# A change to a kernel

A Trainium2 kernel in Tile. Each change is traced through the code before it is run; then its result is given, and at the end why.

## The inputs

From the reference program:

~~~python
D_MODEL = 1024
BATCH = 1
SEQ = 512
DEPTH = 1
GRID_W = 64
CTX_LEN = 256
N_HEADS = 4
D_KEY = D_MODEL // 2
D_VAL = D_MODEL
HEAD_K = D_KEY // N_HEADS
HEAD_V = D_VAL // N_HEADS
DECAY_RANK = 16
DECAY_TAU = 16.0
CHUNK = 64
D_CONV = D_MODEL
CONV_W = 3
D_FF = ((-(-8 * D_MODEL // 3)) + 255) // 256 * 256
EPS = 1e-6
IN_SPLITS = (D_KEY, D_KEY, D_VAL, D_VAL, 2 * DECAY_RANK, D_CONV, D_CONV, D_CONV, D_MODEL, D_MODEL)
N_IN = sum(IN_SPLITS)
kernel_name = "hybrid_gla_shortconv_dit_block"
_drawn_inputs = setup_inputs
def setup_inputs(seed: int = 0) -> dict:
    key = jax.random.key(seed)
    ks = jax.random.split(key, 20)
    nrm = lambda k, shape, s: jax.random.normal(k, shape, jnp.float32) * s
    return {
        "x": nrm(ks[0], (BATCH, SEQ, D_MODEL), 1.0),
        "c": nrm(ks[1], (BATCH, D_MODEL), 1.0),
        "ctx": nrm(ks[2], (BATCH, CTX_LEN, D_MODEL), 1.0),
        "c_ctx": nrm(ks[3], (D_MODEL,), 1.0),
        "w_ada": nrm(ks[4], (DEPTH, D_MODEL, 6 * D_MODEL), 0.5 * D_MODEL ** -0.5),
        "b_ada": nrm(ks[5], (DEPTH, 6 * D_MODEL), 0.01),
        "g_mix": 1.0 + nrm(ks[6], (DEPTH, D_MODEL), 0.02),
        "w_in": nrm(ks[7], (DEPTH, D_MODEL, N_IN), D_MODEL ** -0.5),
        "w_dec_up": nrm(ks[8], (DEPTH, 2, DECAY_RANK, D_KEY), DECAY_RANK ** -0.5),
        "b_dec": nrm(ks[9], (DEPTH, 2, D_KEY), 0.1),
        "g_head": 1.0 + nrm(ks[10], (DEPTH, HEAD_V), 0.02),
        "w_gla_out": nrm(ks[11], (DEPTH, D_VAL, D_MODEL), D_VAL ** -0.5),
        "w_conv": nrm(ks[12], (DEPTH, CONV_W, D_CONV), CONV_W ** -0.5),
        "w_conv_out": nrm(ks[13], (DEPTH, D_CONV, D_MODEL), D_CONV ** -0.5),
        "w_mix_out": nrm(ks[14], (DEPTH, D_MODEL, D_MODEL), D_MODEL ** -0.5),
        "g_ffn": 1.0 + nrm(ks[15], (DEPTH, D_MODEL), 0.02),
        "w_ffn_in": nrm(ks[16], (DEPTH, D_MODEL, 2 * D_FF), D_MODEL ** -0.5),
        "w_ffn_out": nrm(ks[17], (DEPTH, D_FF, D_MODEL), D_FF ** -0.5),
        "g_final": 1.0 + nrm(ks[18], (D_MODEL,), 0.02),
    }
def setup_inputs(seed=0):
    import zlib
    import numpy as np
    out = dict(_drawn_inputs(seed))
    spreads = {}
    factors = {'ctx': 14.554,
     'c_ctx': 22.611,
     'b_ada': 4.45,
     'g_mix': 6.622,
     'w_dec_up': 3.214,
     'b_dec': 64.0,
     'g_head': 176.717,
     'g_ffn': 64.0,
     'g_final': 23.818}
    for name, (base, spread) in spreads.items():
        noise = np.random.default_rng([zlib.crc32(name.encode()), seed]).standard_normal(out[name].shape)
        drawn = base * np.exp(spread * noise) if base else spread * noise
        out[name] = __import__('jax').numpy.asarray(drawn.astype(out[name].dtype))
    for name, factor in factors.items():
        out[name] = (out[name] * factor).astype(out[name].dtype)
    return out
~~~

## The kernel

This version passes the check below. Parts that the changes do not touch are left out, as marked.

~~~python
from contextlib import ExitStack
import concourse.bass as bass
import concourse.tile as tile
from concourse import mybir
from concourse._compat import with_exitstack
from concourse.masks import make_identity
F32 = mybir.dt.float32
F32R = mybir.dt.float32r
BF16 = mybir.dt.bfloat16
U8 = mybir.dt.uint8
AF = mybir.ActivationFunctionType
ALU = mybir.AluOpType
PSUM = bass.MemoryType.PSUM
P = 128
D = 1024
KT = D // P
T = 512
TC = 256
NT = T // P
NC_ = TC // P
H = 4
HV = 256
CH = 64
DFF = 2816
FT = DFF // P
EPS = 1e-6
INV_TAU = 1.0 / 16.0
QSCALE = 128.0 ** -0.5
ORDER0 = "5 B 7 B 9 B 4 B 14 B 1 F0 5 B 1 kt0 1 A 4 F1 kv0 4 kt1 1 A 1 A 2 kv1 3 A 3 o 8 A 13 ot"
ORDER = "10 B 1 B 2 B 6 B 9 B 4 B F0 17 kt0 F1 A 2 kv0 2 kt1 11 kv1 A A 1 A A 2 o 33 ot"
ORDER3 = "3 B 4 B 3 B 12 B 4 B B 9 F1 F0 11 kt0 5 kv0 2 kt1 11 kv1 13 o 10 ot"
CQ, CK, CV, CG, CD = 0, 512, 1024, 2048, 3072
CCB, CCC, CCH, CGA, CGB = 3104, 4128, 5152, 6176, 7200
R_GM, R_GF, R_BA, R_GH, R_BD, R_WC, R_N = 0, 8, 16, 64, 66, 74, 98
@with_exitstack
def hybrid_block(ctx: ExitStack, tc: tile.TileContext, x, c, ctxt, c_ctx, w_ada, b_ada, g_mix, w_in,
# ... lines 37 to 42 left out
    cst = ctx.enter_context(tc.tile_pool(name="cst", bufs=1))
    wp = ctx.enter_context(tc.tile_pool(name="wp", bufs=3))
    up = ctx.enter_context(tc.tile_pool(name="up", bufs=1))
    sm = ctx.enter_context(tc.tile_pool(name="sm", bufs=4))
    ps = ctx.enter_context(tc.tile_pool(name="ps", bufs=8, space=PSUM))
    NU = 10
    NX = 29
    G3 = 4
    def u2(name, dt=F32, shape=(P, 512)):
        return up.tile(list(shape), dt, tag="u2", name=name, bufs=NU)
    def uv(name, dt=F32, shape=(P, 512)):
        return up.tile(list(shape), dt, tag="uv", name=name, bufs=6)
    def hbig(name):
        t = [up.tile([P, 4, T], F32R, tag="hb", name=f"{name}{i}", bufs=4) for i in range(4)]
        return t[:2], t[2:]
    def uh(name, dt=F32, shape=(P, 512)):
        return up.tile(list(shape), dt, tag="uh", name=name, bufs=8)
    def uo(name, dt=F32, shape=(P, 512)):
        return up.tile(list(shape), dt, tag="uo", name=name, bufs=8)
    def ux(name, dt=F32, shape=(P, 512)):
        return ep.tile(list(shape), dt, tag="ux", name=name, bufs=NX)
    def bank(name, shape=(P, 512)):
        return ps.tile(list(shape), F32, tag="ps", name=name, bufs=3)
    def gbank(name, shape=(P, 512)):
        return ps.tile(list(shape), F32, tag="pg", name=name, bufs=5)
    pinned = [False]
    def pin(ins):
        if pinned[0]:
            tc.keep_in_program_order(ins)
    class Pinned:
        def __init__(self, engine):
            self.engine = engine
        def __getattr__(self, op):
            return lambda *a, **k: pin(getattr(self.engine, op)(*a, **k))
    act_, dve = Pinned(nc.scalar), Pinned(nc.vector)
    def f32(ap):
        return ap.bitcast(F32)
    def split(src, hi, lo):
        act_.copy(hi, src)
        dve.tensor_sub(lo, src, f32(hi))
    def raw_unit(src, name):
        a, b = src.shape[0] // P, src.shape[1]
        r = wp.tile([P, a, b], F32, tag="raw", name=f"r_{name}", bufs=4)
        nc.sync.dma_start(r, src.rearrange("(a p) b -> p a b", p=P))
        return r
    def split_raw(r, name):
        shp = list(r.shape)
        hi = wp.tile(shp, F32R, tag="whi", name=f"h_{name}", bufs=4)
        lo = wp.tile(shp, F32R, tag="wlo", name=f"l_{name}", bufs=4)
        split(r, hi, lo)
        return hi, lo
    class Slab:
        def __init__(self, w, c0, n, name, k0=0, k1=KT):
            per = 1024 // n
            self.u = []
            for k in range(k0, k1, per):
                e = min(k + per, k1)
                hl = split_raw(raw_unit(w[k * P:e * P, c0:c0 + n], f"{name}_{k}"), f"{name}_{k}")
                self.u += [(hl, i) for i in range(e - k)]
            self.k0 = k0
        def at(self, k, cs):
            (hi, lo), i = self.u[k - self.k0]
            return hi[:, i, cs], lo[:, i, cs]
    pe_pinned = [False]
    def pe_pin(ins):
        if pinned[0] or pe_pinned[0]:
            tc.keep_in_program_order(ins)
    def mm(*a, **k):
        pe_pin(nc.tensor.matmul(*a, **k))
    def tr(*a):
        pe_pin(nc.tensor.transpose(*a))
    def mm3(o, a, b, start, stop):
        mm(o, a[0], b[0], start=start, stop=False)
        mm(o, a[0], b[1], start=False, stop=False)
        mm(o, a[1], b[0], start=False, stop=stop)
    def rstd_of(ss, n, width, name):
        r = sm.tile([P, n], F32, tag=f"rs{n}", name=f"rs_{name}")
        act_.activation(r, ss, AF.Sqrt, bias=eps, scale=1.0 / width)
        dve.reciprocal(r, r)
        return r
    c_rows = cst.tile([16, P], F32, name="c_rows")
    nc.sync.dma_start(c_rows[0:8, :], c.rearrange("o (r f) -> (o r) f", f=P))
    nc.sync.dma_start(c_rows[8:16, :], c_ctx.rearrange("(r f) -> r f", f=P))
    ident = cst.tile([P, P], F32, name="ident")
    make_identity(nc, ident)
    vrow = u2("vrow")
    vec = cst.tile([P, R_N], F32, name="vec")
    for r0, src in ((R_GM, g_mix), (R_GF, g_ffn), (R_BA, b_ada), (R_GH, g_head)):
        n = src.shape[1] // P
        nc.gpsimd.dma_start(vrow[r0:r0 + n, :P], src.rearrange("o (r f) -> (o r) f", f=P))
    nc.gpsimd.dma_start(vrow[R_BD:R_BD + 8, :P], b_dec[0].rearrange("d (r f) -> (d r) f", f=P))
    nc.gpsimd.dma_start(vrow[R_WC:R_WC + 24, :P], w_conv[0].rearrange("d (r f) -> (d r) f", f=P))
    eps = cst.tile([P, 1], F32, name="eps")
    nc.vector.memset(eps, EPS)
    ones = cst.tile([P, P], F32R, name="ones")
    smask = cst.tile([P, TC + T], BF16, name="smask")
    nc.vector.memset(smask, 1.0)
    nc.vector.memset(smask.rearrange("p (n c) -> p n c", c=CH)[:, :, 0:1], 0.0)
    zeros = cst.tile([P, T], BF16, name="zeros")
    nc.vector.memset(zeros, 0.0)
    masks = []
    for d in range(2):
# ... lines 145 to 152 left out
        mk = cst.tile([P, NT, P], U8, name=f"mask{d}")
        for s_ in range(NT):
            nc.vector.tensor_copy(mk[:, s_, :], m[:, :P])
        masks.append(mk)
    TP = []
    for d in range(2):
        t = cst.tile([P, NT, P], F32, name=f"TP{d}")
        nc.vector.memset(t, 0.0)
        TP.append(t)
    cps = bank("cps")
    nc.tensor.transpose(cps[:, :16], c_rows, ident[:16, :16])
    c2 = cst.tile([P, 16], F32, name="c2")
    silu_c = nc.scalar.activation(c2, cps[:, :16], AF.Silu)
    c2v = c2.rearrange("p (s k) -> p k s", s=2)
    hp = tc.alloc_tile_pool(name="hp", bufs=1)
    cw = hp.tile([P, KT, 32], F32, name="cw")
    nc.vector.memset(cw, 0.0)
    nc.vector.tensor_copy(cw[:, :, 0:2], c2v)
    sel = hp.tile([P, 2], F32, name="sel")
    nc.vector.tensor_add(sel, ident[:, 0:2], ident[:, 32:34])
    nc.vector.tensor_add(sel, sel, ident[:, 64:66])
    nc.vector.tensor_add(sel, sel, ident[:, 96:98])
    xsT = hp.tile([P, KT, T], F32, name="xsT")
    def token_load(i):
        if i < NT:
            xt = hp.tile([P, D], F32, tag="xt", name=f"xt{i}", bufs=4)
            nc.sync.dma_start(xt, x[i * P:(i + 1) * P, :])
        else:
            xt = wp.tile([P, D], F32, tag="raw", name=f"xt{i}", bufs=4)
            nc.sync.dma_start(xt, ctxt[(i - NT) * P:(i - NT + 1) * P, :])
        return xt
    def tokens(i, xt, dst, j):
        junk = u2(f"junk{i}", BF16, (P, D))
        ss = sm.tile([P, 1], F32, tag="ss", name=f"ss{i}")
        nc.scalar.activation(junk, xt, AF.Square, accum_out=ss)
        r = rstd_of(ss, 1, D, f"x{i}")
        nc.vector.tensor_scalar_mul(xt, xt, r)
        for hh_ in range(2):
            tp = gbank(f"xtp{i}_{hh_}", (P, 4, P))
            for k in range(4):
                tr(tp[:, k, :], xt[:, (hh_ * 4 + k) * P:(hh_ * 4 + k + 1) * P], ident)
            if hh_ == 0:
                nc.scalar.copy(dst[0][:, :, j * P:(j + 1) * P], tp)
            else:
                nc.vector.tensor_copy(dst[1][:, :, j * P:(j + 1) * P], tp)
    modT = cst.tile([P, KT, 2, 2], F32, name="modT")
    gs = cst.tile([P, KT, 2], F32, name="gs")
    def ada_load(p_):
        us = []
        for u_ in range(4):
            if u_ % 2 == 0:
                t = wp.tile([P, 2, 2, 256], F32, tag="raw", name=f"wa{p_}{u_}", bufs=4)
            else:
                t = hp.tile([P, 2, 2, 256], F32, tag="wa", name=f"wa{p_}{u_}", bufs=4)
            for a in range(2):
                k = 2 * u_ + a
                nc.sync.dma_start(t[:, a], w_ada[k * P:(k + 1) * P, :2 * D].rearrange("p (s f) -> p s f", s=2)[:, :, p_ * 256:(p_ + 1) * 256])
            us.append(t)
        return us
    def ada_rows(p_, us):
        rows = gbank(f"ada{p_}")
        for k in range(KT):
            g_ = 32 * (k % 4)
            mm(rows[g_:g_ + 32, :], cw[:, k, :], us[k // 2][:, k % 2].rearrange("p s f -> p (s f)"), start=k < 4, stop=k >= 4)
        rsb = u2(f"adar{p_}")
        nc.vector.tensor_copy(rsb, rows)
        return rsb
    hhi, hlo = hbig("h")
    h = [(hhi[k // 4][:, k % 4, :], hlo[k // 4][:, k % 4, :]) for k in range(KT)]
    hc = []
    def mod_split(src, f, j, hi, lo):
        g_, sh = gs[:, f, j:j + 1], modT[:, f, 0, j:j + 1]
        nc.scalar.activation(hi, src, AF.Identity, scale=g_, bias=sh)
        nc.vector.tensor_scalar(src, src, g_, sh, ALU.mult, ALU.add)
        nc.vector.tensor_sub(lo, src, f32(hi))
    def modulate(p_, rsb):
        cp = gbank(f"adac{p_}")
        for f_ in range(2):
            for s_ in range(2):
                o0 = (f_ * 2 + s_) * 2
                mm(cp[:, o0:o0 + 2], rsb[:, s_ * 256 + f_ * P:s_ * 256 + (f_ + 1) * P], sel, start=True, stop=True)
        fs = slice(2 * p_, 2 * p_ + 2)
        ba = vec[:, R_BA:R_BA + 2 * KT].rearrange("p (s f) -> p f s", s=2)
        nc.vector.tensor_tensor(modT[:, fs], cp[:, 0:8].rearrange("p (f s c) -> p f s c", f=2, s=2),
                                ba[:, fs, :].unsqueeze(3).broadcast_to([P, 2, 2, 2]), ALU.add)
        nc.vector.scalar_tensor_tensor(gs[:, fs, :], modT[:, fs, 1, :], 1.0,
                                       vec[:, R_GM + 2 * p_:R_GM + 2 * p_ + 2].unsqueeze(2).broadcast_to([P, 2, 2]), ALU.add, ALU.mult)
        for f in (2 * p_, 2 * p_ + 1):
            mod_split(xsT[:, f, :], f, 0, *h[f])
    def wdu_load():
        wraw = u2("wraw")
        whi_ = u2("wdhi", F32R)
        for d in range(2):
            for r in range(4):
                nc.gpsimd.dma_start(wraw[d * 64 + r * 16:d * 64 + r * 16 + 16, :], w_dec_up[0, d])
        nc.vector.tensor_copy(whi_, wraw)
        for d in range(2):
            a = d * 64
            nc.vector.tensor_copy(wdu[a:a + 32, :], f32(whi_)[a:a + 32, :])
            nc.vector.tensor_sub(wdu[a + 32:a + 64, :], wraw[a + 32:a + 64, :], f32(whi_)[a + 32:a + 64, :])
    wdu = cst.tile([P, 512], F32R, name="wdu")
    ddT = cst.tile([P, TC + T], F32R, name="ddT")
    def proj(slab, j, name, rhs=None, lo=0, n=T, o=None):
        o = bank(name) if o is None else o
        for _ in proj_steps(slab, j, o, rhs, lo, n):
            pass
        return o
    def proj_steps(slab, j, o, rhs=None, lo=0, n=T):
        rhs = rhs or h
        for k in range(KT):
            if k:
                yield
            mm3(o[:, lo:lo + n], slab.at(k, slice(j * P, (j + 1) * P)),
                (rhs[k][0][:, lo:lo + n], rhs[k][1][:, lo:lo + n]), k == 0, k == KT - 1)
    def run(steps):
        for _ in steps:
            pass
    pr = [dict(v=[None] * (NC_ + NT)) for _ in range(H)]
    stv = [u2(f"st{i}", F32, (P, 4, P)) for i in range(2)]
    def v_load(hd, q):
        return raw_unit(w_in[q * 512:(q + 1) * 512, CV + hd * HV:CV + (hd + 1) * HV], f"v{hd}_{q}")
    def v_split(hd, q, r):
        hi, lo = split_raw(r, f"v{hd}_{q}")
        pr[hd].setdefault("vw", []).extend((hi[:, i, :], lo[:, i, :]) for i in range(4))
    def kq_load(hd, q):
        t = wp.tile([P, 4, 256], F32, tag="raw", name=f"r_kq{hd}_{q}", bufs=4)
        nc.sync.dma_start(t[:, :, 0:P], w_in[q * 512:(q + 1) * 512, CK + hd * P:CK + (hd + 1) * P].rearrange("(a p) b -> p a b", p=P))
        nc.sync.dma_start(t[:, :, P:], w_in[q * 512:(q + 1) * 512, CQ + hd * P:CQ + (hd + 1) * P].rearrange("(a p) b -> p a b", p=P))
        return t
    def slab_split(store, key, q, r, name):
        if key not in store:
            store[key] = Slab.__new__(Slab)
            store[key].u, store[key].k0 = [], 0
        hl = split_raw(r, name)
        store[key].u += [(hl, i) for i in range(4)]
    def kq_split(hd, q, r):
        slab_split(pr[hd], "kq", q, r, f"kq{hd}_{q}")
    def v_tile(hd, i):
        units = pr[hd]["vw"]
        o = bank(f"v{hd}_{i}")
        for k in range(KT):
            yield
            a = hc[k] if i < NC_ else h[k]
            j = (i if i < NC_ else i - NC_) * P
            mm3(o[:, :HV], (a[0][:, j:j + P], a[1][:, j:j + P]), units[k], k == 0, k == KT - 1)
        v_done(hd, i, o)
    def v_done(hd, i, o):
        if i % 2 == 0:
            pr[hd]["vt", i // 2] = uv(f"v{hd}_{i // 2}", F32R, (P, 2, HV)), u2(f"vl{hd}_{i // 2}", F32R, (P, 2, HV))
        t = tuple(w_[:, i % 2, :] for w_ in pr[hd]["vt", i // 2])
        split(o[:, :HV], *t)
        pr[hd]["v"][i] = t
        if hd == 0:
            st = stv[i // 4][:, i % 4, :].rearrange("p (d m l r) -> p d m l r", d=2, m=2, l=2)
            ddr = o[:, HV:HV + 32].rearrange("p (d r) -> p d r", d=2)
            ddh = sm.tile([P, 2, 16], F32R, tag="ddh", name=f"ddh{i}", bufs=2)
            dve.tensor_copy(ddh, ddr)
            for m in range(2):
                dve.tensor_copy(st[:, :, m, 0, :], f32(ddh))
                dve.tensor_sub(st[:, :, m, 1, :], ddr, f32(ddh))
    def k_tile(hd, ctx_):
        if "kT" not in pr[hd]:
            pr[hd]["kT"] = gp.tile([P, TC + T], F32, tag="kT", name=f"kT{hd}", bufs=2)
        kT = pr[hd]["kT"]
        if ctx_:
            o = bank(f"kc{hd}")
            yield
            yield from proj_steps(pr[hd]["kq"], 0, o, hc, 0, TC)
            act_.copy(kT[:, :TC], o[:, :TC])
        else:
            o = bank(f"kl{hd}")
            yield
            yield from proj_steps(pr[hd]["kq"], 0, o)
            act_.copy(kT[:, TC:], o)
    def q_tile(hd):
        o = bank(f"q{hd}")
        yield
        yield from proj_steps(pr[hd]["kq"], 1, o)
        pr[hd]["qT"] = gp.tile([P, T], F32, tag="qT", name=f"qT{hd}", bufs=2)
        dve.tensor_scalar_mul(pr[hd]["qT"], o, QSCALE)
    def ddt(i):
        tp = gbank(f"ddt{i}")
        tr(tp[:, :P], stv[i // 4][:, i % 4, :], ident)
        nc.vector.tensor_copy(ddT[:, i * P:(i + 1) * P], tp[:, :P])
    NW = HV + 32
    def w0_load(p_):
        r = hp.tile([P, 2, NW + 256], F32, tag="wr", name=f"r_w0{p_}", bufs=2)
        for d0, c0, n in ((0, CV, HV), (HV, CD, 32), (NW, CK, P), (NW + P, CQ, P)):
            nc.sync.dma_start(r[:, :, d0:d0 + n], w_in[p_ * 256:(p_ + 1) * 256, c0:c0 + n].rearrange("(a p) b -> p a b", p=P))
        return r
    def w0_at(k, a, e):
        return tuple(w_[:, k % 2, a:e] for w_ in w0[k // 2])
    def gather_v(os, src, k):
        for i, o in enumerate(os):
            mm3(o[:, :NW], tuple(w_[:, i * P:(i + 1) * P] for w_ in src[k]), w0_at(k, 0, NW), k == 0, k == KT - 1)
    def gather(o, c0, src, k, n=T):
        mm3(o[:, :n], w0_at(k, c0, c0 + P), tuple(w_[:, :n] for w_ in src[k]), k == 0, k == KT - 1)
    w0 = []
    xts = [token_load(i) for i in range(NT)]
    was = {0: ada_load(0)}
    wr = w0_load(0)
    was[1] = ada_load(1)
    lat = (xsT[:, :4, :], xsT[:, 4:, :])
    vps = bank("vps")
    pe_pinned[0] = True
    for i in range(NT):
        tokens(i, xts[i], lat, i)
    tr(vps[:, :R_N], vrow[:R_N, :P], ident[:R_N, :R_N])
    nc.vector.tensor_copy(vec, vps[:, :R_N])
    rsb = ada_rows(0, was[0])
    modulate(0, rsb)
    w0.append(split_raw(wr, "w00"))
    vo = [(bank if i < 3 else gbank)(f"v0_{NC_ + i}") for i in range(NT)]
    ko, qo = gbank("kl0"), gbank("q0")
    wdu_load()
    def mod_ctx(f):
        t = uh(f"hc{f}", F32R, (P, 2, TC))
        mod_split(xcT[f // 4][:, f % 4, :], f, 1, t[:, 0, :], t[:, 1, :])
        hc.append((t[:, 0, :], t[:, 1, :]))
    for p_ in range(4):
        k = 2 * p_
        if p_ < 3:
            wr = w0_load(p_ + 1)
        if p_ < 2:
            was[p_ + 2] = ada_load(p_ + 2)
        if p_ == 3:
            xts = [token_load(NT + i) for i in range(NC_)]
            xcT = [wp.tile([P, 4, TC], F32, tag="raw", name=f"xcT{i}", bufs=4) for i in range(2)]
        gather_v(vo, h, k)
        gather(ko, NW, h, k)
        gather(qo, NW + P, h, k)
        if p_ < 3:
            rsb = ada_rows(p_ + 1, was[p_ + 1])
        else:
            for i in range(NC_):
                tokens(NT + i, xts[i], xcT, i)
            for f in range(KT):
                mod_ctx(f)
        gather_v(vo, h, k + 1)
        if p_ < 3:
            modulate(p_ + 1, rsb)
            w0.append(split_raw(wr, f"w0{p_ + 1}"))
        gather(ko, NW, h, k + 1)
        gather(qo, NW + P, h, k + 1)
    hp.release()
    gp = tc.alloc_tile_pool(name="gp", bufs=1)
    og = []
    vc = [gbank(f"v0_{i}") for i in range(NC_)]
    for k in range(3):
        gather_v(vc, hc, k)
    v_done(0, NC_, vo[0])
    kc = bank("kc0")
    kT0 = pr[0]["kT"] = gp.tile([P, TC + T], F32, tag="kT", name="kT0", bufs=2)
    nc.scalar.copy(kT0[:, TC:], ko)
    pr[0]["qT"] = gp.tile([P, T], F32, tag="qT", name="qT0", bufs=2)
    nc.vector.tensor_scalar_mul(pr[0]["qT"], qo, QSCALE)
    for i in range(1, NT):
        v_done(0, NC_ + i, vo[i])
    for k in range(3, KT + 3):
        if k < KT:
            gather_v(vc, hc, k)
        gather(kc, NW, hc, k - 3, TC)
    for i in range(NC_):
        v_done(0, i, vc[i])
    nc.scalar.copy(kT0[:, :TC], kc[:, :TC])
    for i in range(NC_, NC_ + NT):
        ddt(i)
    def g3(name, bufs):
        return gp.tile([P, TC + T], F32, tag="g3", name=name, bufs=bufs)
    NCH, NLC, NS = (TC + T) // CH, T // CH, (TC + T) // P
    orders = [list(range(NS)), [1, 0] + list(range(NS - 1, NC_ - 1, -1))]
    def decays(hd):
        t1s, las, bs = [], [], []
        for d in range(2):
            bd = vec[:, R_BD + d * H + hd:R_BD + d * H + hd + 1]
            t1, la = g3(f"t1_{hd}{d}", G3), g3(f"la_{hd}{d}", G3)
            for (o0, n_) in ((0, TC), (TC, T)):
                z = gbank(f"z{hd}{d}{o0}")
                mm(z[:, :n_], wdu[d * 64:(d + 1) * 64, hd * P:(hd + 1) * P], ddT[d * 64:(d + 1) * 64, o0:o0 + n_],
                                 start=True, stop=True)
                act_.activation(t1[:, o0:o0 + n_], z[:, :n_], AF.Abs, bias=bd)
                dve.tensor_scalar(la[:, o0:o0 + n_], z[:, :n_], bd, 0.0, ALU.add, ALU.min)
            t1s.append(t1)
            las.append(la)
            yield
        for d in range(2):
            act_.activation(t1s[d], t1s[d], AF.Exp, scale=-1.0)
        yield
        for d in range(2):
            act_.activation(t1s[d], t1s[d], AF.Ln, bias=1.0)
            dve.tensor_sub(las[d], t1s[d], las[d])
            b = g3(f"b_{hd}{d}", G3)
            if d == 0:
                dve.tensor_tensor_scan(b, smask, las[d], 0.0, ALU.mult, ALU.add)
            else:
                dve.tensor_tensor_scan(b[:, ::-1], smask, las[d][:, ::-1], 0.0, ALU.mult, ALU.add)
            bs.append(b)
            if d == 0:
                yield
        pr[hd]["b"] = bs
    def scaled(hd):
        kT, qT = pr[hd]["kT"], pr[hd]["qT"]
        pr[hd].update(parts=[], k2s=[None, None], q2s=[None, None], decs=[None, None], kts=[None, None], states=[{}, {}])
        def first(d):
            bc = pr[hd]["b"][d].rearrange("p (n c) -> p n c", c=CH)
            mid, last = (CH // 2 - 1, CH - 1) if d == 0 else (CH // 2, 0)
            lat = bc[:, TC // CH:, :]
            X1 = gp.tile([P, NLC, CH], F32, tag="g2", name=f"X1_{hd}{d}", bufs=6)
            dve.tensor_tensor(X1, lat, lat[:, :, mid:mid + 1].broadcast_to([P, NLC, CH]), ALU.subtract)
            k2 = g3(f"k2_{hd}{d}", G3)
            dve.tensor_tensor(k2.rearrange("p (n c) -> p n c", c=CH), bc, bc[:, :, last:last + 1].broadcast_to([P, NCH, CH]), ALU.subtract)
            return bc[:, :, last], X1.rearrange("p n c -> p (n c)"), k2
        def exps1(d, X1):
            q1 = gp.tile([P, T], F32, tag="g2", name=f"q1_{hd}{d}", bufs=6)
            k1 = gp.tile([P, T], F32, tag="g2", name=f"k1_{hd}{d}", bufs=6)
            act_.activation(q1, X1, AF.Exp, scale=-INV_TAU)
            act_.activation(k1, X1, AF.Exp, scale=INV_TAU)
            return q1, k1
        def exps2(d, ends, k2):
            q2 = gp.tile([P, T], F32, tag="g2", name=f"q2_{hd}{d}", bufs=6)
            act_.activation(q2, pr[hd]["b"][d][:, TC:], AF.Exp, scale=-INV_TAU)
            act_.activation(k2, k2, AF.Exp, scale=INV_TAU)
            ed = sm.tile([P, NCH], F32, tag="ed", name=f"ed{hd}{d}")
            act_.activation(ed, ends, AF.Exp, scale=-INV_TAU)
            return q2, ed
        e0, X0, k20 = first(0)
        q10, k10 = exps1(0, X0)
        yield
        e1, X1, k21 = first(1)
        q20, ed0 = exps2(0, e0, k20)
        yield
        dve.tensor_mul(q10, q10, qT)
        dve.tensor_mul(k10, k10, kT[:, TC:])
        q11, k11 = exps1(1, X1)
        yield
        dve.tensor_mul(q20, q20, qT)
        dve.tensor_mul(k20, k20, kT)
        pr[hd]["parts"].append((q10, k10, q20, k20, ed0, 0, 1))
        q21, ed1 = exps2(1, e1, k21)
        yield
        dve.tensor_mul(q11, q11, qT)
        dve.tensor_mul(k11, k11, kT[:, TC:])
        yield
        dve.tensor_mul(q21, q21, qT)
        dve.tensor_mul(k21, k21, kT)
        pr[hd]["parts"].append((q11, k11, q21, k21, ed1, 1, 0))
    def scores(hd, d):
        q1, k1, q2, k2, ed, first_half, second_half = pr[hd]["parts"][d]
        F = gbank(f"F{hd}{d}", (P, NT, P))
        mm(F.rearrange("p s c -> p (s c)"), zeros[:, :P], zeros, start=True, stop=True)
        HC = CH // 2
# ... lines 504 to 521 left out
        dec = sm.tile([P, NS], F32, tag="dec", name=f"dec{hd}{d}")
# ... lines 523 to 526 left out
    def keys(hd, d):
        kt = gp.tile([P, NS - 1, P], F32R, tag="kt", name=f"kt{hd}{d}", bufs=2)
        parts = []
        for a, e in ((0, 2), (2, NS - 1)):
            tp = gbank(f"kt{hd}{d}{a}", (P, 4, P))
            for i in range(a, e):
                s_ = orders[d][i]
                tr(tp[:, i - a, :], pr[hd]["k2s"][d][:, s_ * P:(s_ + 1) * P], ident)
            kl = u2(f"ktl{hd}{d}{a}", F32R, (P, e - a, P))
            split(tp[:, :e - a, :], kt[:, a:e, :], kl)
            parts += [(kt[:, a + i, :], kl[:, i, :]) for i in range(e - a)]
        pr[hd]["kts"][d] = parts
    def recur(hd, d):
        v, kts, decs, states = (pr[hd][n] for n in ("v", "kts", "decs", "states"))
        S = None
        if d == 1:
            pf = gp.tile([P, T], F32, tag="g2", name=f"pf{hd}", bufs=6)
            dve.tensor_add(pf, TP[0].rearrange("p s c -> p (s c)"), TP[1].rearrange("p s c -> p (s c)"))
            pr[hd]["pf"] = [gp.tile([P, T], F32R, tag="g2", name=f"pf{i}{hd}", bufs=6) for i in "hl"]
            split(pf, *pr[hd]["pf"])
        kv = [gbank(f"kv{hd}{d}{i}", (P, 2, HV)) for i in range(3)]
        for i, s_ in enumerate(orders[d][:-1]):
            mm3(kv[i // 2][:, i % 2, :], kts[d][i], v[s_], True, True)
        for i, s_ in enumerate(orders[d][:-1]):
            Sn = gp.tile([P, HV], F32, tag="S", name=f"S{hd}{d}{s_}", bufs=9)
            if S is None:
                dve.tensor_copy(Sn, kv[i // 2][:, i % 2, :])
            else:
                dve.scalar_tensor_tensor(Sn, S, decs[d][:, s_:s_ + 1], kv[i // 2][:, i % 2, :], ALU.mult, ALU.add)
            S = Sn
            states[d][orders[d][i + 1]] = S
    def outputs(hd):
        v, q2s, states = (pr[hd][n] for n in ("v", "q2s", "states"))
        pf = pr[hd]["pf"]
        ss = sm.tile([P, NT], F32, tag="sso", name=f"sso{hd}")
        ops = []
        for s_ in range(NT):
            sl = slice(s_ * P, (s_ + 1) * P)
            if s_ % 2 == 0:
                ob = gbank(f"o{hd}{s_}", (P, 2, HV))
            o = ob[:, s_ % 2, :]
            mm3(o, tuple(w_[:, sl] for w_ in pf), v[NC_ + s_], True, False)
            for d in range(2):
                mm(o, q2s[d][:, sl], states[d][NC_ + s_], start=False, stop=d == 1)
            ops.append(o)
        for s_ in range(NT):
            junk = gp.tile([P, HV], F32, tag="junk", name=f"ju{hd}{s_}")
            act_.activation(junk, ops[s_], AF.Square, accum_out=ss[:, s_:s_ + 1])
        pr[hd]["o"] = ops, rstd_of(ss, NT, HV, f"o{hd}")
    def turned(hd):
        ops, r = pr[hd]["o"]
        ot = [gbank(f"ot{hd}{j}") for j in range(2)]
        for s_ in range(NT):
            on = gp.tile([P, HV], F32, tag="on", name=f"on{hd}{s_}", bufs=2)
            act_.mul(on, ops[s_], r[:, s_:s_ + 1])
            for j in range(2):
                tr(ot[j][:, s_ * P:(s_ + 1) * P], on[:, j * P:(j + 1) * P], ident)
        for j in range(2):
            t = uo(f"og{hd}{j}")
            dve.tensor_scalar_mul(t, ot[j], vec[:, R_GH + j:R_GH + j + 1])
            og.append(t)
        gate()
    mg = [None] * KT
    slabs = {}
    def g_tile(hd, j):
        o = bank(f"g{hd}_{j}")
        yield
        yield from proj_steps(slabs["g", hd], j, o)
        t = gp.tile([P, T], F32, tag="sg", name=f"sg{hd}_{j}", bufs=3)
        act_.activation(t, o, AF.Silu)
        gate_open[2 * hd + j] = t
        gate()
    gate_open = {}
    def gate():
        for i in sorted(gate_open):
            if i < len(og):
                dve.tensor_mul(og[i], og[i], gate_open.pop(i))
    def gb_tile(p_, j):
        o = bank(f"gb{p_}{j}")
        yield
        yield from proj_steps(slabs["gb", p_], j, o)
        mg[2 * p_ + j] = uh(f"m{p_}{j}")
        act_.activation(mg[2 * p_ + j], o, AF.Sigmoid)
    G_ORDER = [("g", 1), ("g", 2), ("gb", 0), ("gb", 1), ("gb", 2), ("g", 3), ("gb", 3)]
    queue = [("g", 0, q) for q in range(2)] + [(a, n_, q) for n_ in range(1, H) for a in ("v", "kq") for q in range(2)] + [(a, n_, q) for a, n_ in G_ORDER for q in range(2)]
    loaded = []
    def load_unit():
        if len(loaded) < len(queue):
            a, n_, q = queue[len(loaded)]
            if a == "v":
                r = v_load(n_, q)
            elif a == "kq":
                r = kq_load(n_, q)
            else:
                c0 = (CG if a == "g" else CGB) + n_ * 256
                r = raw_unit(w_in[q * 512:(q + 1) * 512, c0:c0 + 256], f"{a}{n_}_{q}")
            loaded.append(r)
    splits = [0]
    def split_unit():
        i = splits[0]
        splits[0] += 1
        a, n_, q = queue[i]
        if a == "v":
            v_split(n_, q, loaded[i])
        elif a == "kq":
            kq_split(n_, q, loaded[i])
        else:
            slab_split(slabs, (a, n_), q, loaded[i], f"{a}{n_}_{q}")
        load_unit()
    def fills(hd):
        if hd < 0:
            for j in range(2):
                yield from g_tile(0, j)
        elif hd + 1 < H:
            n_ = hd + 1
            for i in range(NC_ + NT):
                yield from v_tile(n_, i)
            for t in (k_tile(n_, True), k_tile(n_, False), q_tile(n_)):
                yield from t
        else:
            for a, p_ in G_ORDER:
                for j in range(2):
                    yield from (g_tile if a == "g" else gb_tile)(p_, j)
    for _ in range(4):
        load_unit()
    stages = {hd: dict(A=decays(hd), B=scaled(hd)) for hd in range(H)}
    pinned[0] = True
    split_unit()
    split_unit()
    SPLITS0 = (3, 7)
    SPLITS = (3, 34, 60, 61)
    SPLITS3 = (8, 15, 24, 29, 42, 46, 48, 58, 71, 76, 79, 96)
    work, nwork = fills(-1), 0
    def fill(n, hd):
        nonlocal nwork
        for _ in range(n):
            if nwork in (SPLITS0 if hd < 0 else SPLITS if hd + 1 < H else SPLITS3):
                split_unit()
            next(work, None)
            nwork += 1
    fill(4, -1)
    for i in range(NC_):
        ddt(i)
    for _ in range(2):
        next(stages[0]["A"])
# ... lines 672 to 675 left out
    for hd in range(H):
        work, nwork = fills(hd), 0
        for p_ in ((ORDER0 if hd == 0 else ORDER) if hd + 1 < H else ORDER3).split():
            if p_ == "A":
                if hd + 1 < H:
                    next(stages[hd + 1]["A"], None)
            elif p_ == "B":
                next(stages[hd]["B"], None)
            elif p_ in ("ot", "o"):
                (turned if p_ == "ot" else outputs)(hd)
            elif p_[0] in "Fk":
                dict(F=scores, kt=keys, kv=recur)[p_[:-1]](hd, int(p_[-1]))
            else:
                fill(int(p_), hd)
        if hd + 1 < H:
            run(stages[hd + 1]["A"])
            fill(73 - nwork, hd)
    fill(113 - nwork, H - 1)
    pinned[0] = False
    gp.release()
    ep = ctx.enter_context(tc.tile_pool(name="ep", bufs=1))
    mod2 = cst.tile([P, KT], F32, name="mod2")
# ... lines 698 to 700 left out
    def ada_tick():
        for m, q, acc in ada_open:
            o = gbank(f"ad{m}{q}")
            if m != 3:
                for i in range(2):
# ... lines 706 to 737 left out
    ROWS, GW = T // CH, 64
    cu = []
    for pr in range(KT // 2):
# ... lines 741 to 772 left out
    def branch_gate(pr):
        sl_ = Slab(w_in, CGA + pr * 256, 256, f"ga{pr}")
        for j in range(2):
            o = proj(sl_, j, f"ga{pr}{j}")
            sas[pr, j] = ux(f"sa{pr}{j}")
            nc.scalar.activation(sas[pr, j], o, AF.Sigmoid)
    branch_gate(0)
    for pr in range(KT // 2):
# ... lines 781 to 788 left out
        hi, lo = mk(f"ogh{i}", F32R), mk(f"ogl{i}", F32R)
# ... lines 790 to 792 left out
    for pr in range(KT // 2):
# ... lines 794 to 812 left out
        xt = [uo(f"x1_{t}{i}") for i in range(2)]
# ... lines 814 to 816 left out
    sso = cst.tile([P, NT, 2], F32, name="ssm")
# ... lines 818 to 820 left out
    def scale2(t):
        ss = sm.tile([P, 1], F32, tag="ss", name=f"s2_{t}")
        dve.tensor_add(ss, sso[:, t, 0:1], sso[:, t, 1:2])
        r = rstd_of(ss, 1, D, f"f{t}")
        return lambda: gained2(t, r)
    def gained2(t, r):
        for q in range(2):
            xgs[t, q] = u2(f"xg{t}{q}")
            dve.scalar_tensor_tensor(xgs[t, q], x1[t][q], r, gates[4][q], ALU.mult, ALU.mult)
    tps = {}
    def turn2(t):
        for q in range(2):
            tp = tps[t, q] = (gbank if t < 2 else bank)(f"x1t{t}{q}", (P, 4, P))
            for k in range(4):
                tr(tp[:, k, :], xgs[t, q][:, k * P:(k + 1) * P], ident)
    def add2(t, q):
        tmp = tps[t, q, 0] = u2(f"h2t{t}{q}", F32, (P, 4, P))
        dve.tensor_tensor(tmp, tps[t, q], mod2[:, 4 * q:4 * q + 4].unsqueeze(2).broadcast_to([P, 4, P]), ALU.add)
    def split2(t, q):
        split(tps[t, q, 0], h2h[q][:, :, t * P:(t + 1) * P], h2l[q][:, :, t * P:(t + 1) * P])
    def shift2(t):
        for q in range(2):
            tmp = tps[t, q, 0] = u2(f"h2t{t}{q}", F32, (P, 4, P))
            for k in range(4):
                act_.activation(tmp[:, k, :], tps[t, q][:, k, :], AF.Identity, bias=mod2[:, 4 * q + k:4 * q + k + 1])
            split2(t, q)
    def residual(t, ch, o):
        tmp = u2(f"mt{ch}{t}")
        dve.tensor_mul(tmp, o, gates[2][ch])
        dve.tensor_add(x1[t][ch], x1[t][ch], tmp)
        act_.activation(tmp, x1[t][ch], AF.Square, accum_out=sso[:, t, ch:ch + 1])
    def mix(t, ch, sl_, after=None):
        o = bank(f"mx{ch}{t}")
        for k in range(KT):
            mm3(o, tuple(a[:, t * P:(t + 1) * P] for a in me[k]), sl_.at(k, slice(0, 512)), k == 0, k == KT - 1)
            if after and k in after:
                after[k]()
        return o
# ... lines 859 to 868 left out
    def ff_split(a, q):
        slab_split(ff0, a, q, raws[a, q], f"{a}0_{q * 4}")
# ... lines 871 to 873 left out
        def a1():
            add2(1, 0)
            ff_split("fa", 0)
            split2(1, 0)
        def a3():
            add2(1, 1)
            ff_split("fa", 1)
            split2(1, 1)
        def a5():
            gains[2]()
            ff_split("fb", 0)
        return {1: a1, 3: a3, 5: a5}
    pinned[0] = True
# ... lines 887 to 900 left out
    for pr in range(FT // 2):
# ... lines 902 to 927 left out
    sso = cst.tile([P, NT, 3], F32, name="ssf")
    KL = 14
    for ch in range(2):
# ... lines 931 to 936 left out
        for k, t, (o, a, e, _) in steps:
            mm3(o[:, :e - a], tuple(w_[:, t * P:(t + 1) * P] for w_ in act[k]), sl_.at(k, slice(a, e)), k == 0, k == FT - 1)
        for t in range(NT):
# ... lines 940 to 947 left out
            else:
                ss = sm.tile([P, 1], F32, tag="ss", name=f"sf{t}")
# ... lines 950 to 957 left out
_INS = ["x", "c", "ctx", "c_ctx", "w_ada", "b_ada", "g_mix", "w_in", "w_dec_up", "b_dec", "g_head", "w_gla_out",
        "w_conv", "w_conv_out", "w_mix_out", "g_ffn", "w_ffn_in", "w_ffn_out", "g_final"]
_OUTS = [((1, 512, 1024), "float32")]
def kernel(**inputs):
# ... lines 962 to 968 left out
    for name in _INS:
        a = _np.ascontiguousarray(inputs[name])
        arrays[f"in_{name}_dram"] = a
        args.append(nc.dram_tensor(f"in_{name}_dram", a.shape, _mybir.dt.from_np(a.dtype), kind="ExternalInput").ap())
    for i, (shape, dtype) in enumerate(_OUTS):
        dt = _mybir.dt.from_np(_np.dtype(dtype))
        args.append(nc.dram_tensor(f"out_{i}_dram", shape, dt, kind="ExternalOutput").ap())
# ... lines 976 to 980 left out
~~~

## The check

Each version is built for the chip and then run in the instruction-level simulator with its race detector on. The run must end, and the outputs must be finite and agree with the reference within bounds. A version can fail by a data race, a semaphore race, a deadlock, NaN or inf, wrong values, a read of memory that it has not written, or a refusal by the build. The simulator fills memory that was never written with NaN and refuses most reads of bytes that still belong to an earlier tile. Tile gives a tile its slot at its first write; tiles of one tag take their slots in the order in which the code first writes them, while other ready work may be reordered; a deadlock over slots is found when the kernel is built. The race detector takes semaphore waits and drains, with what follows from them, as order. Queue order serves between TensorE's matmuls and transposes, except in the row-tile case below; on another engine it does not order a compute instruction's write after an earlier compute instruction's read, whatever the distance. It also counts as data races, when nothing orders them, two engines on one PSUM bank and 32-partition quadrant, reads included; two matmuls from different row tiles of one tiling mode into one bank and quadrant; and two Pool instructions in which different Q7 cores both read or both write the same 16 partitions, the cores being counted from each operand's start partition. A wait on an engine's compute instruction covers its earlier compute instructions. Most reads of SBUF or PSUM bytes last written under another tensor's name are refused, padding included.

## Change 1, to the kernel above

~~~diff
--- before.py
+++ after.py
@@ -26,7 +26,7 @@
 EPS = 1e-6
 INV_TAU = 1.0 / 16.0
 QSCALE = 128.0 ** -0.5
-ORDER0 = "5 B 7 B 9 B 4 B 14 B 1 F0 5 B 1 kt0 1 A 4 F1 kv0 4 kt1 1 A 1 A 2 kv1 3 A 3 o 8 A 13 ot"
+ORDER0 = "17 B 3 B 4 B 6 B 9 B 1 F0 5 B 1 kt0 1 A 4 F1 kv0 4 kt1 1 A 1 A 2 kv1 3 A 3 o 8 A 13 ot"
 ORDER = "10 B 1 B 2 B 6 B 9 B 4 B F0 17 kt0 F1 A 2 kv0 2 kt1 11 kv1 A A 1 A A 2 o 33 ot"
 ORDER3 = "3 B 4 B 3 B 12 B 4 B B 9 F1 F0 11 kt0 5 kv0 2 kt1 11 kv1 13 o 10 ot"
 CQ, CK, CV, CG, CD = 0, 512, 1024, 2048, 3072
@@ -103,9 +103,8 @@
         def at(self, k, cs):
             (hi, lo), i = self.u[k - self.k0]
             return hi[:, i, cs], lo[:, i, cs]
-    pe_pinned = [False]
     def pe_pin(ins):
-        if pinned[0] or pe_pinned[0]:
+        if pinned[0]:
             tc.keep_in_program_order(ins)
     def mm(*a, **k):
         pe_pin(nc.tensor.matmul(*a, **k))
@@ -162,7 +161,9 @@
     cps = bank("cps")
     nc.tensor.transpose(cps[:, :16], c_rows, ident[:16, :16])
     c2 = cst.tile([P, 16], F32, name="c2")
-    silu_c = nc.scalar.activation(c2, cps[:, :16], AF.Silu)
+    nc.scalar.activation(c2, cps[:, :16], AF.Silu)
+    root = sm.tile([P, 1], F32, tag="ss", name="root")
+    nc.scalar.activation(root, eps, AF.Sqrt)
     c2v = c2.rearrange("p (s k) -> p k s", s=2)
     hp = tc.alloc_tile_pool(name="hp", bufs=1)
     cw = hp.tile([P, KT, 32], F32, name="cw")
@@ -181,20 +182,17 @@
             xt = wp.tile([P, D], F32, tag="raw", name=f"xt{i}", bufs=4)
             nc.sync.dma_start(xt, ctxt[(i - NT) * P:(i - NT + 1) * P, :])
         return xt
-    def tokens(i, xt, dst, j):
+    def normed(i, xt):
         junk = u2(f"junk{i}", BF16, (P, D))
         ss = sm.tile([P, 1], F32, tag="ss", name=f"ss{i}")
-        nc.scalar.activation(junk, xt, AF.Square, accum_out=ss)
-        r = rstd_of(ss, 1, D, f"x{i}")
-        nc.vector.tensor_scalar_mul(xt, xt, r)
+        act_.activation(junk, xt, AF.Square, accum_out=ss)
+        dve.tensor_scalar_mul(xt, xt, rstd_of(ss, 1, D, f"x{i}"))
+    def turn(i, xt, dst, j):
         for hh_ in range(2):
             tp = gbank(f"xtp{i}_{hh_}", (P, 4, P))
             for k in range(4):
                 tr(tp[:, k, :], xt[:, (hh_ * 4 + k) * P:(hh_ * 4 + k + 1) * P], ident)
-            if hh_ == 0:
-                nc.scalar.copy(dst[0][:, :, j * P:(j + 1) * P], tp)
-            else:
-                nc.vector.tensor_copy(dst[1][:, :, j * P:(j + 1) * P], tp)
+            (act_.copy if hh_ == 0 else dve.tensor_copy)(dst[hh_][:, :, j * P:(j + 1) * P], tp)
     modT = cst.tile([P, KT, 2, 2], F32, name="modT")
     gs = cst.tile([P, KT, 2], F32, name="gs")
     def ada_load(p_):
@@ -215,16 +213,16 @@
             g_ = 32 * (k % 4)
             mm(rows[g_:g_ + 32, :], cw[:, k, :], us[k // 2][:, k % 2].rearrange("p s f -> p (s f)"), start=k < 4, stop=k >= 4)
         rsb = u2(f"adar{p_}")
-        nc.vector.tensor_copy(rsb, rows)
+        dve.tensor_copy(rsb, rows)
         return rsb
     hhi, hlo = hbig("h")
     h = [(hhi[k // 4][:, k % 4, :], hlo[k // 4][:, k % 4, :]) for k in range(KT)]
     hc = []
     def mod_split(src, f, j, hi, lo):
         g_, sh = gs[:, f, j:j + 1], modT[:, f, 0, j:j + 1]
-        nc.scalar.activation(hi, src, AF.Identity, scale=g_, bias=sh)
-        nc.vector.tensor_scalar(src, src, g_, sh, ALU.mult, ALU.add)
-        nc.vector.tensor_sub(lo, src, f32(hi))
+        act_.activation(hi, src, AF.Identity, scale=g_, bias=sh)
+        dve.tensor_scalar(src, src, g_, sh, ALU.mult, ALU.add)
+        dve.tensor_sub(lo, src, f32(hi))
     def modulate(p_, rsb):
         cp = gbank(f"adac{p_}")
         for f_ in range(2):
@@ -233,23 +231,26 @@
                 mm(cp[:, o0:o0 + 2], rsb[:, s_ * 256 + f_ * P:s_ * 256 + (f_ + 1) * P], sel, start=True, stop=True)
         fs = slice(2 * p_, 2 * p_ + 2)
         ba = vec[:, R_BA:R_BA + 2 * KT].rearrange("p (s f) -> p f s", s=2)
-        nc.vector.tensor_tensor(modT[:, fs], cp[:, 0:8].rearrange("p (f s c) -> p f s c", f=2, s=2),
-                                ba[:, fs, :].unsqueeze(3).broadcast_to([P, 2, 2, 2]), ALU.add)
-        nc.vector.scalar_tensor_tensor(gs[:, fs, :], modT[:, fs, 1, :], 1.0,
-                                       vec[:, R_GM + 2 * p_:R_GM + 2 * p_ + 2].unsqueeze(2).broadcast_to([P, 2, 2]), ALU.add, ALU.mult)
-        for f in (2 * p_, 2 * p_ + 1):
-            mod_split(xsT[:, f, :], f, 0, *h[f])
+        dve.tensor_tensor(modT[:, fs], cp[:, 0:8].rearrange("p (f s c) -> p f s c", f=2, s=2),
+                          ba[:, fs, :].unsqueeze(3).broadcast_to([P, 2, 2, 2]), ALU.add)
+        dve.scalar_tensor_tensor(gs[:, fs, :], modT[:, fs, 1, :], 1.0,
+                                 vec[:, R_GM + 2 * p_:R_GM + 2 * p_ + 2].unsqueeze(2).broadcast_to([P, 2, 2]), ALU.add, ALU.mult)
+        mod_split(xsT[:, 2 * p_, :], 2 * p_, 0, *h[2 * p_])
+        w0.append(split_raw(wrs[p_], f"w0{p_}"))
+        mod_split(xsT[:, 2 * p_ + 1, :], 2 * p_ + 1, 0, *h[2 * p_ + 1])
     def wdu_load():
         wraw = u2("wraw")
         whi_ = u2("wdhi", F32R)
         for d in range(2):
             for r in range(4):
                 nc.gpsimd.dma_start(wraw[d * 64 + r * 16:d * 64 + r * 16 + 16, :], w_dec_up[0, d])
-        nc.vector.tensor_copy(whi_, wraw)
+        return wraw, whi_
+    def wdu_split(wraw, whi_):
+        dve.tensor_copy(whi_, wraw)
         for d in range(2):
             a = d * 64
-            nc.vector.tensor_copy(wdu[a:a + 32, :], f32(whi_)[a:a + 32, :])
-            nc.vector.tensor_sub(wdu[a + 32:a + 64, :], wraw[a + 32:a + 64, :], f32(whi_)[a + 32:a + 64, :])
+            dve.tensor_copy(wdu[a:a + 32, :], f32(whi_)[a:a + 32, :])
+            dve.tensor_sub(wdu[a + 32:a + 64, :], wraw[a + 32:a + 64, :], f32(whi_)[a + 32:a + 64, :])
     wdu = cst.tile([P, 512], F32R, name="wdu")
     ddT = cst.tile([P, TC + T], F32R, name="ddT")
     def proj(slab, j, name, rhs=None, lo=0, n=T, o=None):
@@ -306,10 +307,10 @@
             st = stv[i // 4][:, i % 4, :].rearrange("p (d m l r) -> p d m l r", d=2, m=2, l=2)
             ddr = o[:, HV:HV + 32].rearrange("p (d r) -> p d r", d=2)
             ddh = sm.tile([P, 2, 16], F32R, tag="ddh", name=f"ddh{i}", bufs=2)
-            dve.tensor_copy(ddh, ddr)
-            for m in range(2):
-                dve.tensor_copy(st[:, :, m, 0, :], f32(ddh))
-                dve.tensor_sub(st[:, :, m, 1, :], ddr, f32(ddh))
+            act_.copy(ddh, ddr)
+            act_.copy(st[:, :, :, 0, :], f32(ddh).unsqueeze(2).broadcast_to([P, 2, 2, 16]))
+            dve.tensor_tensor(st[:, :, :, 1, :], ddr.unsqueeze(2).broadcast_to([P, 2, 2, 16]),
+                              f32(ddh).unsqueeze(2).broadcast_to([P, 2, 2, 16]), ALU.subtract)
     def k_tile(hd, ctx_):
         if "kT" not in pr[hd]:
             pr[hd]["kT"] = gp.tile([P, TC + T], F32, tag="kT", name=f"kT{hd}", bufs=2)
@@ -333,7 +334,7 @@
     def ddt(i):
         tp = gbank(f"ddt{i}")
         tr(tp[:, :P], stv[i // 4][:, i % 4, :], ident)
-        nc.vector.tensor_copy(ddT[:, i * P:(i + 1) * P], tp[:, :P])
+        dve.tensor_copy(ddT[:, i * P:(i + 1) * P], tp[:, :P])
     NW = HV + 32
     def w0_load(p_):
         r = hp.tile([P, 2, NW + 256], F32, tag="wr", name=f"r_w0{p_}", bufs=2)
@@ -348,75 +349,96 @@
     def gather(o, c0, src, k, n=T):
         mm3(o[:, :n], w0_at(k, c0, c0 + P), tuple(w_[:, :n] for w_ in src[k]), k == 0, k == KT - 1)
     w0 = []
+    def warm(n):
+        o = bank("warm")
+        for _ in range(n):
+            mm(o, zeros[:, :P], zeros, start=True, stop=True)
+    was = {0: ada_load(0)}
     xts = [token_load(i) for i in range(NT)]
-    was = {0: ada_load(0)}
-    wr = w0_load(0)
+    wrs = [w0_load(0)]
     was[1] = ada_load(1)
+    wdu_ = wdu_load()
     lat = (xsT[:, :4, :], xsT[:, 4:, :])
+    pinned[0] = True
+    warm(24)
+    rsb = ada_rows(0, was[0])
+    normed(0, xts[0])
     vps = bank("vps")
-    pe_pinned[0] = True
+    tr(vps[:, :R_N], vrow[:R_N, :P], ident[:R_N, :R_N])
+    dve.tensor_copy(vec, vps[:, :R_N])
     for i in range(NT):
-        tokens(i, xts[i], lat, i)
-    tr(vps[:, :R_N], vrow[:R_N, :P], ident[:R_N, :R_N])
-    nc.vector.tensor_copy(vec, vps[:, :R_N])
-    rsb = ada_rows(0, was[0])
+        if i + 1 < NT:
+            normed(i + 1, xts[i + 1])
+        warm(4)
+        turn(i, xts[i], lat, i)
+    wdu_split(*wdu_)
     modulate(0, rsb)
-    w0.append(split_raw(wr, "w00"))
+    warm(6)
     vo = [(bank if i < 3 else gbank)(f"v0_{NC_ + i}") for i in range(NT)]
     ko, qo = gbank("kl0"), gbank("q0")
-    wdu_load()
     def mod_ctx(f):
         t = uh(f"hc{f}", F32R, (P, 2, TC))
         mod_split(xcT[f // 4][:, f % 4, :], f, 1, t[:, 0, :], t[:, 1, :])
         hc.append((t[:, 0, :], t[:, 1, :]))
+    def gather_kq(k):
+        gather(ko, NW, h, k)
+        gather(qo, NW + P, h, k)
     for p_ in range(4):
         k = 2 * p_
         if p_ < 3:
-            wr = w0_load(p_ + 1)
+            wrs.append(w0_load(p_ + 1))
         if p_ < 2:
             was[p_ + 2] = ada_load(p_ + 2)
-        if p_ == 3:
+        if p_ == 2:
             xts = [token_load(NT + i) for i in range(NC_)]
+        gather_v(vo, h, k)
+        if p_ == 0:
+            gather_kq(k)
+            gather_v(vo, h, k + 1)
+            gather_kq(k + 1)
+            rsb = ada_rows(1, was[1])
+            warm(3)
+            modulate(1, rsb)
+        elif p_ < 3:
+            rsb = ada_rows(p_ + 1, was[p_ + 1])
+            gather_kq(k)
+            modulate(p_ + 1, rsb)
+            if p_ == 2:
+                for i in range(NC_):
+                    normed(NT + i, xts[i])
+            gather_v(vo, h, k + 1)
+            gather_kq(k + 1)
+        else:
             xcT = [wp.tile([P, 4, TC], F32, tag="raw", name=f"xcT{i}", bufs=4) for i in range(2)]
-        gather_v(vo, h, k)
-        gather(ko, NW, h, k)
-        gather(qo, NW + P, h, k)
-        if p_ < 3:
-            rsb = ada_rows(p_ + 1, was[p_ + 1])
-        else:
             for i in range(NC_):
-                tokens(NT + i, xts[i], xcT, i)
-            for f in range(KT):
+                turn(NT + i, xts[i], xcT, i)
+            for f in range(4):
                 mod_ctx(f)
-        gather_v(vo, h, k + 1)
-        if p_ < 3:
-            modulate(p_ + 1, rsb)
-            w0.append(split_raw(wr, f"w0{p_ + 1}"))
-        gather(ko, NW, h, k + 1)
-        gather(qo, NW + P, h, k + 1)
+            gather_kq(k)
+            gather_v(vo, h, k + 1)
+            gather_kq(k + 1)
+    for f in range(4, KT):
+        mod_ctx(f)
     hp.release()
     gp = tc.alloc_tile_pool(name="gp", bufs=1)
     og = []
+    kT0 = pr[0]["kT"] = gp.tile([P, TC + T], F32, tag="kT", name="kT0", bufs=2)
+    act_.copy(kT0[:, TC:], ko)
+    pr[0]["qT"] = gp.tile([P, T], F32, tag="qT", name="qT0", bufs=2)
+    dve.tensor_scalar_mul(pr[0]["qT"], qo, QSCALE)
     vc = [gbank(f"v0_{i}") for i in range(NC_)]
-    for k in range(3):
-        gather_v(vc, hc, k)
-    v_done(0, NC_, vo[0])
-    kc = bank("kc0")
-    kT0 = pr[0]["kT"] = gp.tile([P, TC + T], F32, tag="kT", name="kT0", bufs=2)
-    nc.scalar.copy(kT0[:, TC:], ko)
-    pr[0]["qT"] = gp.tile([P, T], F32, tag="qT", name="qT0", bufs=2)
-    nc.vector.tensor_scalar_mul(pr[0]["qT"], qo, QSCALE)
-    for i in range(1, NT):
+    kc = gbank("kc0")
+    for i in range(NT):
         v_done(0, NC_ + i, vo[i])
-    for k in range(3, KT + 3):
+    for k in range(KT + 2):
         if k < KT:
             gather_v(vc, hc, k)
-        gather(kc, NW, hc, k - 3, TC)
-    for i in range(NC_):
-        v_done(0, i, vc[i])
-    nc.scalar.copy(kT0[:, :TC], kc[:, :TC])
-    for i in range(NC_, NC_ + NT):
-        ddt(i)
+        if k >= 2:
+            gather(kc, NW, hc, k - 2, TC)
+    def head0_ctx():
+        for i in range(NC_):
+            v_done(0, i, vc[i])
+        act_.copy(kT0[:, :TC], kc[:, :TC])
     def g3(name, bufs):
         return gp.tile([P, TC + T], F32, tag="g3", name=name, bufs=bufs)
     NCH, NLC, NS = (TC + T) // CH, T // CH, (TC + T) // P
@@ -585,7 +607,6 @@
             t = uo(f"og{hd}{j}")
             dve.tensor_scalar_mul(t, ot[j], vec[:, R_GH + j:R_GH + j + 1])
             og.append(t)
-        gate()
     mg = [None] * KT
     slabs = {}
     def g_tile(hd, j):
@@ -593,14 +614,17 @@
         yield
         yield from proj_steps(slabs["g", hd], j, o)
         t = gp.tile([P, T], F32, tag="sg", name=f"sg{hd}_{j}", bufs=3)
+        if hd == 0:
+            dve.tensor_copy(t, o)
+            g_open.append((j, t))
+            return
+        for i, t_ in g_open:
+            act_.activation(t_, t_, AF.Silu)
+            dve.tensor_mul(og[i], og[i], t_)
+        g_open.clear()
         act_.activation(t, o, AF.Silu)
-        gate_open[2 * hd + j] = t
-        gate()
-    gate_open = {}
-    def gate():
-        for i in sorted(gate_open):
-            if i < len(og):
-                dve.tensor_mul(og[i], og[i], gate_open.pop(i))
+        dve.tensor_mul(og[2 * hd + j], og[2 * hd + j], t)
+    g_open = []
     def gb_tile(p_, j):
         o = bank(f"gb{p_}{j}")
         yield
@@ -650,17 +674,20 @@
     for _ in range(4):
         load_unit()
     stages = {hd: dict(A=decays(hd), B=scaled(hd)) for hd in range(H)}
-    pinned[0] = True
     split_unit()
+    head0_ctx()
     split_unit()
+    for i in range(NC_, NC_ + NT):
+        ddt(i)
     SPLITS0 = (3, 7)
     SPLITS = (3, 34, 60, 61)
+    SPLITS1 = (25, 34, 60, 61)
     SPLITS3 = (8, 15, 24, 29, 42, 46, 48, 58, 71, 76, 79, 96)
     work, nwork = fills(-1), 0
     def fill(n, hd):
         nonlocal nwork
         for _ in range(n):
-            if nwork in (SPLITS0 if hd < 0 else SPLITS if hd + 1 < H else SPLITS3):
+            if nwork in (SPLITS0 if hd < 0 else SPLITS1 if hd == 0 else SPLITS if hd + 1 < H else SPLITS3):
                 split_unit()
             next(work, None)
             nwork += 1
~~~

### Trace

1. The hunks, in order.
- `ORDER0`: where the B steps of head 0 sit among the fills.
- `pe_pin`: only `pinned[0]` is tested.
- `root`: a new `sm` tile of tag "ss", plus a Sqrt activation.
- `tokens` becomes `normed` and `turn`, on `act_`/`dve`; tags "u2", "ss", "pg".
- `ada_rows`, `mod_split`, `modulate`: pinned engines; `w0.append(split_raw(wrs[p_], ...))` moves in here; tags "whi", "wlo", "wr".
- `wdu_load`/`wdu_split`: the load is separated from the split.
- `v_done`: `ddh` copy on ACT; `st` written by broadcasts.
- `ddt`: pinned copy.
- `warm(n)`: a new `bank("warm")`, tag "ps" with 3 slots, n matmuls.
- Prologue: `pinned[0] = True` moves up; loads reordered; `warm(24)`, `warm(4)`, `warm(6)`, `warm(3)`; the loop over `p_` rearranged.
- After `hp.release()`: `kc` moves to `gbank`; `head0_ctx` is deferred.
- `gate` is removed; `g_open` comes in.
- Tail: `split_unit`, `head0_ctx`, `ddt` order; `SPLITS1`.

2. `ORDER0` and the B steps. Are there still enough B steps before `F0`? Old: B after 5, 7, 9, 4, 14, then F0 and one more B. New: B after 17, 3, 4, 6, 9, then F0 and one more. Five precede F0 in both. `parts[0]` is appended between the third and fourth yield, so by the fourth call. It exists at F0. `parts[1]` is complete at the sixth call, before `F1`. Closed.

3. `root`. `eps` is memset earlier by `nc.vector.memset(eps, EPS)`, and `root` is written and never read. It takes one of four "ss" slots and is released after its write. Input and output are both [128,1] F32 in SBUF, legal for ScalarE. Closed.

4. `normed`/`turn`. `normed(i + 1, ...)` comes before `turn(i, ...)`. Does `turn` read an unnormed tile? `normed(0)` precedes the loop and each later one runs a trip ahead. For the context tiles, `normed(NT + i)` runs at `p_ == 2` and `turn` at `p_ == 3`. Closed by those lines.

5. `modulate` and `vec`. `vec` is written by `dve.tensor_copy(vec, vps[:, :R_N])` before the token loop, and `modulate(0, rsb)` comes after it. `wrs[p_]`: `modulate(p_ + 1)` runs in trip `p_`, after `wrs.append(w0_load(p_ + 1))`, so index `p_ + 1` exists. `w0[p_]` is needed by `gather_v(vo, h, 2*p_)`: it is appended in `modulate(p_)`, a trip earlier. Closed.

6. `wdu` and `v_done`. `wraw` is DMA-loaded over eight 16-row blocks, all 128 rows, before `wdu_split` reads it. The new `st` writes cover m = 0, 1 for l = 0 and l = 1, the same elements as the old loop. `ddr.unsqueeze(2)` is [P,2,1,16], broadcast to [P,2,2,16]; the subtract has one PSUM input, `ddr`, and one SBUF input. That keeps to the one-PSUM-tensor limit the Trainium skill gives for VectorE. Closed.

7. `warm` and the "ps" tag. `bank` is `ps.tile(..., tag="ps", bufs=3)`, so three banks exist for this tag and five for "pg". First writes in code order:
- `cps`: read by the Silu, then free.
- `warm(24)`: one tile, matmuls only, free after its last matmul.
- `vps`: read by `dve.tensor_copy(vec, ...)`, then free.
- four `warm(4)` tiles, each free after its matmuls.
- `warm(6)`: free after six matmuls.
- `vo[0]`, `vo[1]`, `vo[2]`, from `(bank if i < 3 else gbank)`.

Up to here each new tile finds a slot as earlier ones end, since no release waits on later PE work.

8. The trip `p_ = 0`. `gather_v(vo, h, 0)` writes `vo[0]`, `vo[1]` and `vo[2]` with `k == 0` as start: the three "ps" slots are taken. `gather_kq(0)` writes `ko` and `qo`, and `vo[3]` also sits in "pg", so "pg" holds three. Then `gather_v(vo, h, 1)`, `gather_kq(1)`, and `ada_rows(1, ...)` on the fourth "pg" slot. Next comes `warm(3)`, whose `o = bank("warm")` needs a fourth "ps" slot at its first matmul.

Who can free one? The readers of `vo[i]` are `v_done(0, NC_ + i, vo[i])`, after the whole loop. The tiles' writers also continue: `gather_v` for k = 2 to 7 accumulates with start only at k = 0 and stop at `KT - 1` = 7. No slot of `vo[0..2]` can be released before k = 7 is issued and `v_done` has read the bank.

9. Could the warm matmuls simply be delayed past those gathers? `mm` ends in `pe_pin`, which calls `tc.keep_in_program_order(ins)` when `pinned[0]` is set. `pinned[0] = True` is set before `warm(24)` and stays set through this point. So the matmuls of `warm(3)` keep their place on TensorE ahead of `modulate(1, rsb)`'s matmuls and ahead of `gather_v(vo, h, 2)`.

The ring: `warm(3)` waits for a slot of `vo[0]`; that waits for `v_done`; that waits for the k = 7 gather; that stands behind `warm(3)` on TensorE. There is a second link as well: `h[2]` for k = 2 is made in `modulate(1, ...)`, whose `cp` matmuls follow `warm(3)`. Nothing outside the ring releases a "ps" slot. Deadlock over slots.

10. Could `warm` find another bank? `ps` gives 3 slots to "ps" and 5 to "pg", eight banks in all, the 8 banks per partition that the Trainium skill states for PSUM. The "warm" tile names "ps" explicitly, so "pg" slots cannot serve it. The ring stands.

11. Remaining places, "pg" at the end of the prologue. `vo[3]`, `ko`, `qo`, `vc[0]`, `vc[1]` fill five. `kc` is the sixth, and `ko` and `qo` are read by `act_.copy` and `dve.tensor_scalar_mul` placed earlier, with no need of later PE work. No ring here.

12. `g_open`. The last head's `ot` falls after 87 fills. At 8 `next` calls per tile the first g3 tile, the eleventh, begins at about 80 and runs its closing lines at the 89th call, so `og[6]` exists. The "sg" tag has 3 slots: two waiting g0 tiles and one new. Closed.

13. `SPLITS1`. For head 0 the kq units split at 25 and 34; `k_tile` starts after six v tiles of 8, at 48. Closed.

14. Weighing. The only fault found is the `warm(3)` slot ring at `p_ = 0`. It depends on no timing, since TensorE is pinned and the three "ps" banks are held by accumulations unfinished until k = 7. It should be met at build time, before any value is computed. The forecast is a deadlock.

Verdict before the run: it deadlocks (chance of passing: 4 in 100).

### Result

The version deadlocked.

~~~text
DeadlockException: Deadlock detected!
Tile r_w03_526 (needed by I-527, InstDMACopy from kernel.py::342) is waiting for a slot of tag 'wr' of pool 'hp' (bufs=2); all of that tag's slots are held by r_w01_360, r_w02_445.
Tile warm_424 (needed by I-425, InstMatmult from kernel.py::110) is waiting for a slot of tag 'ps' of pool 'ps' (bufs=3); all of that tag's slots are held by v0_2_354, v0_3_355, v0_4_356.
Tile xt4_531 (needed by I-532, InstDMACopy from kernel.py::183) is waiting for a slot of tag 'raw' of pool 'wp' (bufs=4); all of that tag's slots are held by wa20_365, wa22_371, wa30_450, wa32_456.
If the tiles on a line above must be live at the same time, raise bufs= for their tag or give some of them another tag.
  line 1003, in kernel: with _tile.TileContext(nc) as tc:
~~~

## Trying a fix

Steps 8 to 10 found this fault: `warm_424` at I-425 is the `warm(3)` tile, and `v0_2_354`, `v0_3_355`, `v0_4_356` are `vo[0..2]` on the three "ps" slots. The `r_w03_526` and `xt4_531` waits follow from the stalled ring. "pg" has two spare slots there, so that call belongs on `gbank`.

~~~diff
--- before.py
+++ after.py
@@ -350,6 +350,6 @@
         mm3(o[:, :n], w0_at(k, c0, c0 + P), tuple(w_[:, :n] for w_ in src[k]), k == 0, k == KT - 1)
     w0 = []
-    def warm(n):
-        o = bank("warm")
+    def warm(n, alloc=bank):
+        o = alloc("warm")
         for _ in range(n):
             mm(o, zeros[:, :P], zeros, start=True, stop=True)
@@ -398,5 +398,5 @@
             gather_kq(k + 1)
             rsb = ada_rows(1, was[1])
-            warm(3)
+            warm(3, gbank)
             modulate(1, rsb)
         elif p_ < 3:
~~~

At `warm(3)` the "pg" tag holds `vo[3]`, `ko`, `qo` and the `ada1` rows, so the fifth slot is free. `adac1` then takes the slot that the copy into `rsb` or the end of the three matmuls frees; neither waits on later TensorE work. The "raw" and "wr" holders are released by `ada_rows` and `modulate` in earlier code. The remaining risk is a fault in the rearranged, pinned tail that the deadlock hid. Chance of passing: 85 in 100.

The patched version passed the check.

The run confirms that taking the `warm(3)` tile from "pg" cures the fault and keeps every warm matmul; the patched version was not run on a chip. Two statements need correcting. "two spare slots" holds only once `rsb` is copied; before that, four of five are held. "in earlier code" fails for `wa30` and `wa32`: `ada_rows(3, ...)` follows the `xt4` load. Given up is some "pg" slack. The code shows no other place to mend.

## Why change 1 failed

A new tile needs a slot of its own tag, and a slot is free only after the last use of the tile in it. `keep_in_program_order` removes the one escape, which is running the later gathers first.

Before the change no warm tile existed. The only later "ps" tile near these accumulations was `kc`, and `bank("kc0")` stood after `v_done(0, NC_, vo[0])`, the reader that frees a slot. In the patched version the tile's tag has slots whose release needs nothing pinned behind it.

On a chip. The build stops while the instructions are being ordered, so no program exists and nothing reaches a chip.

The trace in hindsight. The forecast was right. Steps 8 and 9 decided it, and step 10's count of slots holds. Recounted: five B before `F0`, 87 fills before `ot`, the eleventh tile closing at call 89, all hold. Step 12's two waiting "sg" tiles rest partly on left-out lines, where the rest of `fills(-1)` is presumably drained. Step 14 called the ring the only fault, and the pass of the patched version bears that out: the `r_w03` and `xt4` waits in the message went with it, so they were consequences and not second causes.

To carry over. When a pinned helper takes a fresh PSUM tile between matmuls of a long accumulation, count that tag's open accumulations against its bufs at every call, and check that at least one slot is free there, or is released by work that does not stand behind the call.
